# Finer interleaving of the feed-forward blocks: two-step first product, placement of the combined activations, and a last-but-one down-projection spread over two trips

A Trainium2 kernel in Tile, reviewed for correctness before it was run.

## The reference

~~~python
import math
import jax, jax.numpy as jnp
from jax import lax
import numpy as np
D_MODEL = 1024
BATCH = 1
SEQ = 512
DEPTH = 2
D_MIX = 2 * D_MODEL
M_HEADS = 4
M_HEAD_DIM = D_MIX // 4 // M_HEADS
M_WIDTH = M_HEADS * M_HEAD_DIM
M_CONV = 4
M_CHUNK = 128
S_WIDTH = D_MIX // 2
S_HEAD_DIM = 64
S_HEADS = S_WIDTH // S_HEAD_DIM
S_GROUPS = 4
S_STATE = 128
S_CONV = 4
S_CHUNK = 128
C_WIDTH = D_MIX - M_WIDTH - S_WIDTH
C_KERNEL = 31
D_FF = ((8 * D_MODEL // 3 + 255) // 256) * 256
RMS_EPS = 1e-6
LN_EPS = 1e-5
M_INIT_LOG = -1e30
IN_SIZES = (M_WIDTH, M_WIDTH, M_WIDTH, M_WIDTH, M_HEADS, M_HEADS,
            S_WIDTH, S_WIDTH + 2 * S_GROUPS * S_STATE, S_HEADS, 2 * C_WIDTH)
D_IN_PROJ = sum(IN_SIZES)
kernel_name = "hybrid_mlstm_ssd_convmodule_macaron"
def rmsnorm(x, g):
    xf = x.astype(jnp.float32)
    y = xf * lax.rsqrt(jnp.mean(xf * xf, axis=-1, keepdims=True) + RMS_EPS)
    return (y * g.astype(jnp.float32)).astype(x.dtype)
def group_rmsnorm(x, g, n_groups):
    shp = x.shape
    xf = x.astype(jnp.float32).reshape(shp[:-1] + (n_groups, shp[-1] // n_groups))
    y = xf * lax.rsqrt(jnp.mean(xf * xf, axis=-1, keepdims=True) + RMS_EPS)
    return (y.reshape(shp) * g.astype(jnp.float32)).astype(x.dtype)
def layernorm(x, g, b):
    xf = x.astype(jnp.float32)
    mu = jnp.mean(xf, axis=-1, keepdims=True)
    xc = xf - mu
    y = xc * lax.rsqrt(jnp.mean(xc * xc, axis=-1, keepdims=True) + LN_EPS)
    return (y * g.astype(jnp.float32) + b.astype(jnp.float32)).astype(x.dtype)
def causal_dwconv(x, w, b):
    width = w.shape[0]
    y = lax.conv_general_dilated(
        x, w[:, None, :].astype(x.dtype), window_strides=(1,),
        padding=[(width - 1, 0)], dimension_numbers=("NWC", "WIO", "NWC"),
        feature_group_count=x.shape[-1])
    return y + b.astype(x.dtype)
def swiglu(h, wg, wu, wd):
    return (jax.nn.silu(h @ wg) * (h @ wu)) @ wd
def split_cols(a, sizes):
    out, off = [], 0
    for s in sizes:
        out.append(a[..., off:off + s])
        off += s
    return out
def mlstm_chunkwise(q, k, v, i_pre, f_pre):
    bsz, s, nh, dh = q.shape
    L = M_CHUNK
    nc = s // L
    f32 = jnp.float32
    def chunks(a):
        return a.astype(f32).reshape(bsz, nc, L, nh, -1).transpose(1, 0, 3, 2, 4)
    qc = chunks(q)
    kc = chunks(k) * (dh ** -0.5)
    vc = chunks(v)
    ic = chunks(i_pre[..., None])[..., 0]
    fc = chunks(jax.nn.log_sigmoid(f_pre.astype(f32))[..., None])[..., 0]
    causal = jnp.tril(jnp.ones((L, L), dtype=bool))
    def step(carry, inp):
        C, n, m = carry
        qb, kb, vb, ib, fb = inp
        b = jnp.cumsum(fb, axis=-1)
        g = b[..., -1]
        dmat = jnp.where(causal, b[..., :, None] - b[..., None, :] + ib[..., None, :], -jnp.inf)
        inter = b + m[..., None]
        m_t = jnp.maximum(inter, jnp.max(dmat, axis=-1))
        w = jnp.exp(dmat - m_t[..., None])
        sqk = jnp.einsum("bhtd,bhsd->bhts", qb, kb) * w
        a = jnp.exp(inter - m_t)
        num = jnp.einsum("bhts,bhse->bhte", sqk, vb) + a[..., None] * jnp.einsum("bhed,bhtd->bhte", C, qb)
        den = jnp.sum(sqk, axis=-1) + a * jnp.einsum("bhd,bhtd->bht", n, qb)
        h = num / jnp.maximum(jnp.abs(den), jnp.exp(-m_t))[..., None]
        u = g[..., None] - b + ib
        m_new = jnp.maximum(g + m, jnp.max(u, axis=-1))
        ws = jnp.exp(u - m_new[..., None])
        decay = jnp.exp(g + m - m_new)
        C_new = decay[..., None, None] * C + jnp.einsum("bhs,bhse,bhsd->bhed", ws, vb, kb)
        n_new = decay[..., None] * n + jnp.einsum("bhs,bhsd->bhd", ws, kb)
        return (C_new, n_new, m_new), h
    init = (jnp.zeros((bsz, nh, dh, dh), f32), jnp.zeros((bsz, nh, dh), f32),
            jnp.full((bsz, nh), M_INIT_LOG, f32))
    _, hs = lax.scan(step, init, (qc, kc, vc, ic, fc))
    return hs.transpose(1, 0, 3, 2, 4).reshape(bsz, s, nh, dh)
def ssd_chunkwise(xs, dt, A, Bm, Cm):
    bsz, s, nh, hp = xs.shape
    ng, ns = Bm.shape[2], Bm.shape[3]
    r = nh // ng
    L = S_CHUNK
    nc = s // L
    f32 = jnp.float32
    X = xs.astype(f32) * dt[..., None]
    adt = dt * A
    xc = X.reshape(bsz, nc, L, ng, r, hp).transpose(1, 0, 3, 4, 2, 5)
    ac = adt.reshape(bsz, nc, L, ng, r).transpose(1, 0, 3, 4, 2)
    bc = Bm.astype(f32).reshape(bsz, nc, L, ng, ns).transpose(1, 0, 3, 2, 4)
    cc = Cm.astype(f32).reshape(bsz, nc, L, ng, ns).transpose(1, 0, 3, 2, 4)
    causal = jnp.tril(jnp.ones((L, L), dtype=bool))
    def step(hstate, inp):
        xb, ab, bb, cb = inp
        cs = jnp.cumsum(ab, axis=-1)
        lmat = jnp.exp(jnp.where(causal, cs[..., :, None] - cs[..., None, :], -jnp.inf))
        cbm = jnp.einsum("bgtn,bgsn->bgts", cb, bb)
        y_diag = jnp.einsum("bgrts,bgrsp->bgrtp", cbm[:, :, None] * lmat, xb)
        y_off = jnp.einsum("bgtn,bgrpn->bgrtp", cb, hstate) * jnp.exp(cs)[..., None]
        decay_s = jnp.exp(cs[..., -1:] - cs)
        h_new = jnp.exp(cs[..., -1])[..., None, None] * hstate + \
            jnp.einsum("bgsn,bgrs,bgrsp->bgrpn", bb, decay_s, xb)
        return h_new, y_diag + y_off
    init = jnp.zeros((bsz, ng, r, hp, ns), f32)
    _, ys = lax.scan(step, init, (xc, ac, bc, cc))
    return ys.transpose(1, 0, 4, 2, 3, 5).reshape(bsz, s, nh, hp)
def hybrid_mixer(h, w_in, w_out, mlstm_conv_w, mlstm_conv_b, mlstm_gate_b, mlstm_norm,
                 ssd_conv_w, ssd_conv_b, ssd_dt_bias, ssd_a_log, ssd_d, ssd_norm,
                 cm_conv_w, cm_conv_b, cm_ln_g, cm_ln_b):
    bsz, s, _ = h.shape
    f32 = jnp.float32
    proj = h @ w_in
    q, k, v, o, i_pre, f_pre, z, xbc, dt, glu = split_cols(proj, IN_SIZES)
    qk = jax.nn.silu(causal_dwconv(jnp.concatenate([q, k], axis=-1), mlstm_conv_w, mlstm_conv_b))
    q, k = qk[..., :M_WIDTH], qk[..., M_WIDTH:]
    heads = lambda a: a.reshape(bsz, s, M_HEADS, M_HEAD_DIM)
    hm = mlstm_chunkwise(heads(q), heads(k), heads(v),
                         i_pre + mlstm_gate_b[:M_HEADS], f_pre + mlstm_gate_b[M_HEADS:])
    hm = jax.nn.sigmoid(o) * hm.reshape(bsz, s, M_WIDTH).astype(h.dtype)
    hm = group_rmsnorm(hm, mlstm_norm, M_HEADS)
    xbc = jax.nn.silu(causal_dwconv(xbc, ssd_conv_w, ssd_conv_b))
    gn = S_GROUPS * S_STATE
    xs, Bm, Cm = xbc[..., :S_WIDTH], xbc[..., S_WIDTH:S_WIDTH + gn], xbc[..., S_WIDTH + gn:]
    dtp = jax.nn.softplus((dt + ssd_dt_bias).astype(f32))
    A = -jnp.exp(ssd_a_log.astype(f32))
    xs_h = xs.reshape(bsz, s, S_HEADS, S_HEAD_DIM)
    y = ssd_chunkwise(xs_h, dtp, A,
                      Bm.reshape(bsz, s, S_GROUPS, S_STATE), Cm.reshape(bsz, s, S_GROUPS, S_STATE))
    y = y + ssd_d.astype(f32)[:, None] * xs_h.astype(f32)
    y = y.reshape(bsz, s, S_WIDTH).astype(h.dtype) * jax.nn.silu(z)
    y = group_rmsnorm(y, ssd_norm, S_GROUPS)
    u = glu[..., :C_WIDTH] * jax.nn.sigmoid(glu[..., C_WIDTH:])
    u = causal_dwconv(u, cm_conv_w, cm_conv_b)
    u = jax.nn.silu(layernorm(u, cm_ln_g, cm_ln_b))
    return jnp.concatenate([hm, y, u], axis=-1) @ w_out
def setup_inputs(seed: int = 0) -> dict:
    key = jax.random.key(seed)
    ks = jax.random.split(key, 27)
    f32 = jnp.float32
    nrm = lambda kk, shape, scale: jax.random.normal(kk, shape, f32) * scale
    gain = lambda kk, n: 1.0 + nrm(kk, (DEPTH, n), 0.02)
    x = nrm(ks[0], (BATCH, SEQ, D_MODEL), 1.0)
    gate_noise = nrm(ks[10], (DEPTH, 2 * M_HEADS), 0.1)
    gate_base = jnp.concatenate([jnp.zeros((M_HEADS,), f32), jnp.linspace(3.0, 6.0, M_HEADS, dtype=f32)])
    dt0 = jnp.exp(jax.random.uniform(ks[14], (DEPTH, S_HEADS), f32, math.log(1e-3), math.log(1e-1)))
    dt_bias = dt0 + jnp.log(-jnp.expm1(-dt0))
    a_log = jnp.log(jax.random.uniform(ks[15], (DEPTH, S_HEADS), f32, 1.0, 16.0))
    return {
        "x": x,
        "ffn1_norm": gain(ks[1], D_MODEL),
        "ffn1_w_gate": nrm(ks[2], (DEPTH, D_MODEL, D_FF), D_MODEL ** -0.5),
        "ffn1_w_up": nrm(ks[3], (DEPTH, D_MODEL, D_FF), D_MODEL ** -0.5),
        "ffn1_w_down": nrm(ks[4], (DEPTH, D_FF, D_MODEL), D_FF ** -0.5),
        "mix_norm": gain(ks[5], D_MODEL),
        "w_in": nrm(ks[6], (DEPTH, D_MODEL, D_IN_PROJ), D_MODEL ** -0.5),
        "w_out": nrm(ks[7], (DEPTH, D_MIX, D_MODEL), D_MIX ** -0.5),
        "mlstm_conv_w": nrm(ks[8], (DEPTH, M_CONV, 2 * M_WIDTH), M_CONV ** -0.5),
        "mlstm_conv_b": nrm(ks[9], (DEPTH, 2 * M_WIDTH), 0.02),
        "mlstm_gate_b": gate_base + gate_noise,
        "mlstm_norm": gain(ks[11], M_WIDTH),
        "ssd_conv_w": nrm(ks[12], (DEPTH, S_CONV, S_WIDTH + 2 * S_GROUPS * S_STATE), S_CONV ** -0.5),
        "ssd_conv_b": nrm(ks[13], (DEPTH, S_WIDTH + 2 * S_GROUPS * S_STATE), 0.02),
        "ssd_dt_bias": dt_bias,
        "ssd_a_log": a_log,
        "ssd_d": 1.0 + nrm(ks[16], (DEPTH, S_HEADS), 0.1),
        "ssd_norm": gain(ks[17], S_WIDTH),
        "cm_conv_w": nrm(ks[18], (DEPTH, C_KERNEL, C_WIDTH), C_KERNEL ** -0.5),
        "cm_conv_b": nrm(ks[19], (DEPTH, C_WIDTH), 0.02),
        "cm_ln_g": gain(ks[20], C_WIDTH),
        "cm_ln_b": nrm(ks[21], (DEPTH, C_WIDTH), 0.02),
        "ffn2_norm": gain(ks[22], D_MODEL),
        "ffn2_w_gate": nrm(ks[23], (DEPTH, D_MODEL, D_FF), D_MODEL ** -0.5),
        "ffn2_w_up": nrm(ks[24], (DEPTH, D_MODEL, D_FF), D_MODEL ** -0.5),
        "ffn2_w_down": nrm(ks[25], (DEPTH, D_FF, D_MODEL), D_FF ** -0.5),
        "final_norm": 1.0 + nrm(ks[26], (D_MODEL,), 0.02),
    }
def reference(x, ffn1_norm, ffn1_w_gate, ffn1_w_up, ffn1_w_down, mix_norm, w_in, w_out,
              mlstm_conv_w, mlstm_conv_b, mlstm_gate_b, mlstm_norm,
              ssd_conv_w, ssd_conv_b, ssd_dt_bias, ssd_a_log, ssd_d, ssd_norm,
              cm_conv_w, cm_conv_b, cm_ln_g, cm_ln_b,
              ffn2_norm, ffn2_w_gate, ffn2_w_up, ffn2_w_down, final_norm):
    for l in range(DEPTH):
        x = x + 0.5 * swiglu(rmsnorm(x, ffn1_norm[l]), ffn1_w_gate[l], ffn1_w_up[l], ffn1_w_down[l])
        x = x + hybrid_mixer(rmsnorm(x, mix_norm[l]), w_in[l], w_out[l],
                             mlstm_conv_w[l], mlstm_conv_b[l], mlstm_gate_b[l], mlstm_norm[l],
                             ssd_conv_w[l], ssd_conv_b[l], ssd_dt_bias[l], ssd_a_log[l], ssd_d[l], ssd_norm[l],
                             cm_conv_w[l], cm_conv_b[l], cm_ln_g[l], cm_ln_b[l])
        x = x + 0.5 * swiglu(rmsnorm(x, ffn2_norm[l]), ffn2_w_gate[l], ffn2_w_up[l], ffn2_w_down[l])
    return rmsnorm(x, final_norm)
_first_inputs = setup_inputs
def setup_inputs(seed=0):
    import zlib
    import numpy as np
    out = dict(_first_inputs(seed))
    spreads = {}
    factors = {'ffn1_norm': 3.737,
     'mlstm_conv_b': 4.218,
     'mlstm_norm': 5.138,
     'ssd_conv_b': 2.769,
     'ssd_norm': 3.816,
     'cm_conv_b': 3.766,
     'cm_ln_g': 7.28,
     'cm_ln_b': 7.484,
     'ffn2_norm': 6.155,
     'final_norm': 2.811}
    for name, (base, spread) in spreads.items():
        noise = np.random.default_rng([zlib.crc32(name.encode()), seed]).standard_normal(out[name].shape)
        drawn = base * np.exp(spread * noise) if base else spread * noise
        out[name] = __import__('jax').numpy.asarray(drawn.astype(out[name].dtype))
    for name, factor in factors.items():
        out[name] = (out[name] * factor).astype(out[name].dtype)
    return out
_narrow_inputs = setup_inputs
def setup_inputs(seed=0):
    out = dict(_narrow_inputs(seed))
    wider = {'mlstm_norm': 4.54, 'ssd_norm': 4.46, 'cm_ln_g': 4.71, 'cm_ln_b': 4.32, 'final_norm': 3.16}
    for name, times in wider.items():
        mean = out[name].mean()
        out[name] = (mean + times * (out[name] - mean)).astype(out[name].dtype)
    return out
_drawn_inputs = setup_inputs
def setup_inputs(seed=0):
    import zlib
    import numpy as np
    out = dict(_drawn_inputs(seed))
    spreads = {}
    factors = {}
    for name, (base, spread) in spreads.items():
        noise = np.random.default_rng([zlib.crc32(name.encode()), seed]).standard_normal(out[name].shape)
        drawn = base * np.exp(spread * noise) if base else spread * noise
        out[name] = __import__('jax').numpy.asarray(drawn.astype(out[name].dtype))
    for name, factor in factors.items():
        out[name] = (out[name] * factor).astype(out[name].dtype)
    return out
~~~

## The kernel before

This version passed the check below.

Parts that the change does not touch are left out, as marked.

~~~python
from itertools import chain
from contextlib import ExitStack, contextmanager
import concourse.bass as bass
import concourse.tile as tile
from concourse import mybir
from concourse._compat import with_exitstack
from concourse.masks import make_identity
F32 = mybir.dt.float32
F32R = mybir.dt.float32r
AF = mybir.ActivationFunctionType
ALU = mybir.AluOpType
PSUM = bass.MemoryType.PSUM
DRAM = bass.MemoryType.DRAM
P = 128
S = 512
D = 1024
KT = D // P
NCH = S // P
MH = 4
SH = 16
SG = 4
CK = 31
RMS_EPS = 1e-6
LN_EPS = 1e-5
NEG = -1e30
C_Q, C_K, C_V, C_O, C_I = 0, 512, 1024, 1536, 2048
C_Z, C_XS, C_B, C_C, C_DT, C_GA, C_GB = 2056, 3080, 4104, 4616, 5128, 5144, 5656
LATE = 3000
EARLY = 100
AFTER = 40
SOON = 200
@with_exitstack
def trunk(ctx: ExitStack, tc: tile.TileContext, I: dict, out: bass.AP):
    nc = tc.nc
    depth = I["ffn1_norm"].shape[0]
    dff = I["ffn1_w_gate"].shape[2]
    mul, add, sub, mx, mn = ALU.mult, ALU.add, ALU.subtract, ALU.max, ALU.min
    const = ctx.enter_context(tc.tile_pool(name="const", bufs=1))
    wp = ctx.enter_context(tc.tile_pool(name="wp", bufs=1))
    ap_ = ctx.enter_context(tc.tile_pool(name="ap", bufs=1))
    tp = ctx.enter_context(tc.tile_pool(name="tp", bufs=1))
    class Phase:
        @contextmanager
        def __call__(self, name):
            with tc.tile_pool(name=name, bufs=1) as self.pool:
                yield
        def tile(self, *args, **kwargs):
            return self.pool.tile(*args, **kwargs)
    mp_ = Phase()
    dr = ctx.enter_context(tc.tile_pool(name="dr", bufs=1, space=DRAM))
    ps_p = ctx.enter_context(tc.tile_pool(name="ps_p", bufs=4, space=PSUM))
    ps_m = ctx.enter_context(tc.tile_pool(name="ps_m", bufs=4, space=PSUM))
    def pacc():
        return ps_p.tile([P, S], F32, tag="acc", name="pacc")
    def pmix():
        return ps_m.tile([P, S], F32, tag="mix", name="pmix")
    def tmp():
        return tp.tile([P, S], F32, tag="t", name="tmp", bufs=6)
    def atile():
        return ap_.tile([P, S], F32R, tag="a", name="atile", bufs=12)
    def mtile():
        return mp_.tile([P, S], F32, tag="m", name="mtile", bufs=9)
    ident = const.tile([P, P], F32, name="ident")
    make_identity(nc, ident)
    ones = const.tile([P, P], F32, name="ones")
    nc.vector.memset(ones, 1.0)
    tri = const.tile([P, P], F32, name="tri")
    nc.gpsimd.affine_select(tri, ones, pattern=[[1, P]], base=0, channel_multiplier=-1,
                            compare_op=ALU.is_ge, fill=0.0)
    eps_r = const.tile([P, 1], F32, name="eps_r")
    nc.vector.memset(eps_r, RMS_EPS)
    eps_l = const.tile([P, 1], F32, name="eps_l")
    nc.vector.memset(eps_l, LN_EPS)
    xT = [const.tile([P, S], F32, name=f"xT{k}") for k in range(KT)]
    xh = [const.tile([P, S], F32R, name=f"xh{k}") for k in range(KT)]
    xl = [const.tile([P, S], F32R, name=f"xl{k}") for k in range(KT)]
    upads = [const.tile([P, S + CK - 1], F32, name=f"upad{i}") for i in range(2)]
    for t in upads:
        nc.gpsimd.memset(t[:, 0:CK - 1], 0.0)
    @contextmanager
    def shifted(n):
        before = tc.cur_priority
        tc.cur_priority = before + n
        yield
        tc.cur_priority = before
    def columns(name, items, bufs=1, eng=nc.gpsimd):
        st = tp.tile([P, P], F32, tag="pst", name="pst", bufs=1)
        n = 0
        off = []
        for src in items:
            v = src.rearrange("(n p) -> n p", p=P)
            off.append(n)
            eng.dma_start(st[n:n + v.shape[0], :], v)
            n += v.shape[0]
        yield
        col = const.tile([P, n], F32, tag=name, name=name, bufs=bufs)
# ... lines 97 to 103 left out
    def stream(src, nk, n):
        with shifted(-early[0]):
            raw = wp.tile([P, 2048], F32, tag="raw", name="raw", bufs=3)
            v = raw[:, :nk * n].rearrange("p (k n) -> p k n", n=n)
            k0 = c0 = 0
            for s in src if isinstance(src, list) else [src]:
                k, w = s.shape[1:]
                nc.sync.dma_start(v[:, k0:k0 + k, c0:c0 + w], s)
                k0, c0 = (k0, c0 + w) if k == nk else (k0 + k, c0)
        return v
    def half():
        return mp_.tile([P, 1024], F32, tag="half", name="half", bufs=6)
    def halves(src):
        out = []
        for j in range(2):
            with shifted(-early[0]):
                v = half().rearrange("p (k n) -> p k n", n=512)
                nc.sync.dma_start(v, src[:, 2 * j:2 * j + 2, :])
                out.append(v)
        return out
    def split_w(v):
        with shifted(-early[0]):
            nk, n = v.shape[1], v.shape[2]
            hi = wp.tile([P, 1024], F32R, tag="whi", name="whi", bufs=3)
            lo = wp.tile([P, 1024], F32R, tag="wlo", name="wlo", bufs=3)
            hv = hi[:, :nk * n].rearrange("p (k n) -> p k n", n=n)
            lv = lo[:, :nk * n].rearrange("p (k n) -> p k n", n=n)
            nc.scalar.copy(hv, v)
            nc.vector.tensor_tensor(lv, v, hv.bitcast(F32), op=sub)
        return hv, lv
    def split_a(src):
        h, lo = atile(), atile()
        nc.scalar.copy(h, src)
        nc.vector.tensor_tensor(lo, src, h.bitcast(F32), op=sub)
        return h, lo
    def mm3(ps, terms, start=True, stop=True):
        n = len(terms)
        for k, (wh, wl, ah, al) in enumerate(terms):
            nc.tensor.matmul(ps, wh, ah, start=start and k == 0, stop=False)
            nc.tensor.matmul(ps, wh, al, start=False, stop=False)
            nc.tensor.matmul(ps, wl, ah, start=False, stop=stop and k == n - 1)
    def proj(v, m):
        hv, lv = split_w(v[:, :, m * P:(m + 1) * P])
# ... lines 147 to 149 left out
    def rstd_cols(ps, n, eps, r=None):
        if r is None:
            r = tp.tile([P, NCH], F32, tag="rc", name="rc", bufs=4)
# ... lines 153 to 160 left out
    def stat(s, n, eps, r=None):
        ps = pmix()
        for c in range(NCH):
            nc.tensor.matmul(ps[:, c:c + 1], s[:, c * P:(c + 1) * P], ones[:, 0:1], start=True, stop=True)
        return rstd_cols(ps[:, 0:NCH], n, eps, r)
    class Norm:
        def __init__(self, gcol):
            self.g = gcol
            self.sums = None
            self.ss = tp.tile([P, S], F32, tag="ss", name="ss", bufs=1)
# ... lines 171 to 173 left out
        def split(self, k, src=None):
            src = xT[k] if src is None else src
            nc.scalar.activation(xh[k], src, AF.Copy, scale=self.g[:, k:k + 1])
            nc.vector.scalar_tensor_tensor(xl[k], src, self.g[:, k:k + 1], xh[k].bitcast(F32), op0=mul, op1=sub)
        def square(self, k):
            if k == 0:
                nc.scalar.activation(self.ss, xT[k], AF.Square)
            else:
                sq = tmp()
                nc.scalar.activation(sq, xT[k], AF.Square)
                nc.vector.tensor_tensor(self.ss, self.ss, sq, op=add)
        def finish(self):
            self.R = tp.tile([P, S], F32, tag="R", name="R", bufs=1)
            with shifted(AFTER):
                self.r = tp.tile([P, NCH], F32, tag="nr", name="nr", bufs=2)
                stat(self.ss, D, eps_r, self.r) if self.sums is None else rstd_cols(self.sums, D, eps_r, self.r)
                nc.scalar.copy(self.R, rows(self.r))
            return self
        def combine(self):
            self.comb = []
            for k in range(KT // 2):
                lo = mp_.tile([P, 1024], F32R, tag="c", name="clo", bufs=8)
                hi = mp_.tile([P, 1024], F32R, tag="c", name="chi", bufs=8)
                g1, g2 = tmp(), tmp()
                nc.vector.tensor_scalar(g1, xT[k], self.g[:, k:k + 1], None, op0=mul)
                nc.vector.tensor_scalar(g2, xT[k + 4], self.g[:, k + 4:k + 5], None, op0=mul)
                a, b, c, d = g1[:, 0:256], g1[:, 256:512], g2[:, 0:256], g2[:, 256:512]
                t = half()
                a5, a6, a7, a3 = [t[:, i * 256:(i + 1) * 256] for i in range(4)]
                nc.vector.tensor_tensor(a5, d, b, op=sub)
                nc.vector.scalar_tensor_tensor(a6, a5, -1.0, a, op0=mul, op1=sub)
                nc.vector.tensor_tensor(a7, a, b, op=sub)
                nc.vector.scalar_tensor_tensor(a3, a6, -1.0, c, op0=mul, op1=sub)
                nc.scalar.copy(hi, t)
                nc.vector.tensor_tensor(lo, t, hi.bitcast(F32), op=sub)
                self.comb.append((hi, lo))
        def left(self, name, k, t):
            if name in ("11", "12", "22"):
                c = (name[0] == "2") * 256 + t * P
                k += (name[1] == "2") * 4
                return xh[k][:, c:c + P], xl[k][:, c:c + P]
            c = ("5", "6", "7", "3").index(name) * 256 + t * P
            return [v[:, c:c + P] for v in self.comb[k]]
        def apply(self):
            for k in range(KT):
                t = atile().bitcast(F32)
                nc.vector.scalar_tensor_tensor(t, xT[k], self.g[:, k:k + 1], self.R, op0=mul, op1=mul)
                nc.scalar.copy(xh[k], t)
                nc.vector.tensor_tensor(xl[k], t, xh[k].bitcast(F32), op=sub)
    def contract(acts, wrows, scale, nxt):
        for _ in contraction(acts, wrows, scale, nxt):
            pass
    def contraction(acts, wrows, scale, nxt):
        nk = len(acts)
        per = 2048 // nk // (2 * P) * 2 * P
        step = 1024 // nk // P * P
        for o in range(0, D, per):
            v = stream([w[:, o:o + per].rearrange("(k p) d -> p k d", p=P) for w in wrows], nk, per)
            for q in range(0, per, step):
                hv, lv = split_w(v[:, :, q:q + step])
                tiles = [[(hv[:, k, m * P:(m + 1) * P], lv[:, k, m * P:(m + 1) * P], *acts[k]) for k in range(nk)]
                         for m in range(step // P)]
                pss = []
                if o + q == 0:
                    pss = [pacc() for _ in tiles[0:2]]
                    for part in (slice(0, nk - 1), slice(nk - 1, nk)):
                        for ps, terms in zip(pss, tiles):
                            mm3(ps, terms[part], part.start == 0, part.stop == nk)
                for m, terms in enumerate(tiles):
                    d = (o + q) // P + m
                    if m < len(pss):
                        ps = pss[m]
                    else:
                        ps = pacc()
                        mm3(ps, terms)
                    if scale == 1.0:
                        nc.vector.tensor_tensor(xT[d], ps, xT[d], op=add)
                    else:
                        nc.vector.scalar_tensor_tensor(xT[d], ps, scale, xT[d], op0=mul, op1=add)
                    if nxt is not None:
                        nxt.prep(d)
                    if d % 2:
                        yield
    def gated(nrm, wg, wu, c0, acts):
        g1 = halves(wg[:, 0:4, c0:c0 + 512])
        u1 = halves(wu[:, 0:4, c0:c0 + 512])
        g2 = stream(wg[:, 4:8, c0:c0 + 512], 4, 512)
        g2 = [g2[:, 0:2, :], g2[:, 2:4, :]]
        u2 = halves(wu[:, 4:8, c0:c0 + 512])
        def product(left, right, ps, start=True):
            more = dict(skip_group_check=not start)
            split = [split_w(v) for v in right]
            for j, t in ((0, 0), (0, 1), (1, 0), (1, 1)) if left != "22" else ((0, 0), (1, 0), (0, 1), (1, 1)):
                    hv, lv = split[j]
                    for i in range(2):
                        k = 2 * j + i
                        ah, al = nrm.left(left, k, t)
                        nc.tensor.matmul(ps[t], ah, hv[:, i, :], start=start and k == 0, stop=False, **more)
                        nc.tensor.matmul(ps[t], ah, lv[:, i, :], start=False, stop=False, **more)
                        nc.tensor.matmul(ps[t], al, hv[:, i, :], start=False, stop=k == 3, **more)
        def plus(a, b):
            with shifted(-early[0]):
                for v, w in zip(a, b):
                    nc.vector.tensor_tensor(v, v, w, op=add)
        r = nrm.r
        two = range(2)
        A = [pacc() for _ in two]
        product("11", g1, A)
        u = [mp_.tile([P, S], F32, tag="u", name="u", bufs=3) for _ in two]
        with shifted(-SOON):
            for t in two:
                nc.scalar.copy(u[t], A[t])
        yield
        plus(g1, u1)
        C = [pacc() for _ in two]
        product("5", g1, C)
        product("12", g2, A, start=False)
        gate = [tmp() for _ in two]
        with shifted(-SOON):
            for t in two:
                nc.scalar.activation(gate[t], A[t], AF.Silu, scale=r[:, t:t + 1])
        plus(g1, u2)
        B = [pmix() for _ in two]
        product("6", g1, B)
        w = [tmp() for _ in two]
        with shifted(-SOON):
            for t in two:
                nc.vector.tensor_tensor(u[t], B[t], u[t], op=add)
                nc.vector.tensor_tensor(w[t], C[t], u[t], op=add)
        plus(u1, u2)
        E = [pacc() for _ in two]
        product("7", u1, E)
        with shifted(-SOON):
            for t in two:
                nc.vector.tensor_tensor(w[t], E[t], w[t], op=add)
        product("3", u2, C, start=False)
        act = [tmp() for _ in two] + w
        with shifted(-SOON):
            for t in two:
                nc.vector.tensor_tensor(act[t], C[t], u[t], op=add)
                nc.vector.scalar_tensor_tensor(act[t], act[t], r[:, t:t + 1], gate[t], op0=mul, op1=mul)
        plus(g1, g2)
        product("22", g1, E, start=False)
        with shifted(-SOON):
            for t in two:
                nc.vector.tensor_tensor(u[t], E[t], u[t], op=add)
                nc.scalar.activation(u[t], u[t], AF.Silu, scale=r[:, 2 + t:3 + t])
                nc.vector.scalar_tensor_tensor(w[t], w[t], r[:, 2 + t:3 + t], u[t], op0=mul, op1=mul)
        yield
        for m in range(4):
            ps = pmix()
            for c in range(NCH):
                nc.tensor.transpose(ps[:, c * P:(c + 1) * P], act[c][:, m * P:(m + 1) * P], ident)
            acts.append(split_a(ps))
        yield
    def ffn(nrm, wg, wu, wd, nxt, side=iter(()), pair=None, ready=(), final=None):
        ready = list(ready)
        wg = wg.rearrange("(k p) f -> p k f", p=P)
        wu = wu.rearrange("(k p) f -> p k f", p=P)
        blocks = [([], f) for f in range(256, dff, 512)]
        blocks = [(gated(nrm, wg, wu, f, acts), acts, f) for acts, f in blocks]
        for gi in range(len(blocks) + 1):
            last = gi == len(blocks)
            if gi == 0:
                acts, f0 = [], 0
                vg, vu = pair or [stream(w[:, :, 0:256], KT, 256) for w in (wg, wu)]
                ahead = not ready
                if ahead:
                    nrm.combine()
                for m in range(2):
                    pg, pu = ready.pop(0) if ready else (proj(vg, m), proj(vu, m))
                    a, b = tmp(), tmp()
                    nc.vector.tensor_tensor(a, pg, nrm.R, op=mul)
                    nc.scalar.activation(a, a, AF.Silu)
                    nc.vector.tensor_tensor(b, pu, nrm.R, op=mul)
                    nc.vector.tensor_tensor(a, a, b, op=mul)
                    acts.append(split_a(a))
                if not ahead:
                    nrm.combine()
                early[0] = EARLY
            else:
                steps, acts, f0 = blocks[gi - 1]
                next(steps)
            if not last:
                next(blocks[gi][0])
            if gi:
                if last and final:
                    final.gather()
                next(steps)
            next(side, None)
            after = nxt() if nxt and last else None
            sign = 0.5 if gi == 0 else -0.5
            if last and final:
                final.finish(acts, wd[f0:f0 + len(acts) * P, :], sign)
            else:
                contract(acts, [wd[f0:f0 + len(acts) * P, :]], sign, after)
        return after
    def squares(tiles):
        s = tmp()
        nc.scalar.activation(s, tiles[0], AF.Square)
        for t in tiles[1:]:
            q = tmp()
            nc.scalar.activation(q, t, AF.Square)
            nc.vector.tensor_tensor(s, s, q, op=add)
        return s
    def mixer(l, nrm, par, nxt):
        R = nrm.R
        W = I["w_in"][l].rearrange("(k p) c -> p k c", p=P)
        WO = I["w_out"][l]
        def cols(c0, n):
            return W[:, :, c0:c0 + n]
        graw = tmp()[:, 0:KT * 24].rearrange("p (k n) -> p k n", n=24)
        nc.gpsimd.dma_start(graw[:, :, 0:8], cols(C_I, 8))
        nc.gpsimd.dma_start(graw[:, :, 8:24], cols(C_DT, 16))
        brow = mp_.tile([P, 56], F32, tag="brow", name="brow")
        nc.gpsimd.dma_start(brow[:, 0:8], I["mlstm_gate_b"][l:l + 1, :].partition_broadcast(P))
        nc.gpsimd.dma_start(brow[:, 8:24], I["ssd_dt_bias"][l:l + 1, :].partition_broadcast(P))
        nc.gpsimd.dma_start(brow[:, 24:40], I["ssd_a_log"][l:l + 1, :].partition_broadcast(P))
        nc.gpsimd.dma_start(brow[:, 40:56], I["ssd_d"][l:l + 1, :].partition_broadcast(P))
        drow = brow[:, 40:56].rearrange("p (o h) -> p o h", o=1).broadcast_to([P, NCH, SH])
        sm = lambda n, nm: mp_.tile([P, n], F32, tag=nm, name=nm)
        dt = sm(64, "dt").rearrange("p (c h) -> p c h", h=SH)
        nlc = sm(64, "nlc").rearrange("p (c h) -> p c h", h=SH)
        dte = sm(64, "dte").rearrange("p (c h) -> p c h", h=SH)
        et = sm(64, "et").rearrange("p (c h) -> p c h", h=SH)
        ecs = sm(64, "ecs").rearrange("p (c h) -> p c h", h=SH)
        ssd_rows = dr.tile([SH, S], F32, tag="ssd_rows", name="ssd_rows", bufs=1)
        av = sm(16, "av").rearrange("p (c h) -> p c h", h=MH)
        en = sm(16, "en").rearrange("p (c h) -> p c h", h=MH)
        ws = sm(12, "ws").rearrange("p (c h) -> p c h", h=MH)
        dec = sm(8, "dec")
        ml_rows = dr.tile([MH, 7 * P], F32, tag="ml_rows", name="ml_rows", bufs=1)
        ml_dec = dr.tile([1, MH * 2], F32, tag="ml_dec", name="ml_dec", bufs=1)
        cs = lambda c: slice(c * P, (c + 1) * P)
        end = lambda t, c: t[:, (c + 1) * P - 1:(c + 1) * P]
        def gates():
            gw = mp_.tile([P, KT, 48], F32R, tag="gw", name="gw")
# ... lines 411 to 422 left out
            scratch = tmp()
            part = lambda o, n: scratch[:, o:o + n]
            gt = part(0, 96).rearrange("p (c h) -> p c h", h=24)
            ptv = pt[:, 0:192].rearrange("p (c h) -> p c h", h=48)
            nc.vector.tensor_tensor(gt, ptv[:, :, 0:24],
                                    brow[:, 0:24].rearrange("p (o h) -> p o h", o=1).broadcast_to([P, NCH, 24]),
                                    op=add)
            nc.vector.tensor_tensor(gt, gt, ptv[:, :, 24:48], op=add)
            e = part(96, 80).rearrange("p (c h) -> p c h", h=20)
            s1 = part(176, 80).rearrange("p (c h) -> p c h", h=20)
            s2 = part(256, 80).rearrange("p (c h) -> p c h", h=20)
            lp = part(336, 80).rearrange("p (c h) -> p c h", h=20)
            arow = sm(16, "arow")
            with tc.issue_after(nc.scalar.activation(e, gt[:, :, 4:24], AF.Abs).ins):
                nc.scalar.activation(arow, brow[:, 24:40], AF.Exp)
            nc.scalar.activation(e, e, AF.Exp, scale=-1.0)
# ... lines 439 to 445 left out
            nc.vector.scalar_tensor_tensor(lp, lp, 2.0, s1, op0=add, op1=mul)
            cin = part(416, 80).rearrange("p (c h) -> p c h", h=20)
            nc.vector.scalar_tensor_tensor(cin[:, :, 0:4], gt[:, :, 4:8], 0.0, lp[:, :, 0:4], op0=mn, op1=sub)
            nc.vector.scalar_tensor_tensor(dt, gt[:, :, 8:24], 0.0, lp[:, :, 4:20], op0=mx, op1=add)
# ... lines 450 to 454 left out
            cflat = cin.rearrange("p c h -> p (c h)")
            nc.tensor.matmul(pc[:, 0:80], tri, cflat, start=True, stop=True)
            nc.tensor.matmul(pc[:, 80:160], ones, cflat, start=True, stop=True)
            lt = sm(160, "lt")
            nc.vector.tensor_copy(lt, pc[:, 0:160])
# ... lines 460 to 486 left out
            for c in range(NCH):
                init = NEG if c == 0 else mc[:, c - 1:c]
                nc.vector.tensor_tensor_scan(Mx[:, cs(c)], ar[:, cs(c)], ar[:, cs(c)], init, op0=mx, op1=mx)
                nc.vector.tensor_tensor(mc[:, c:c + 1], end(Mx, c), end(lr, c), op=add)
# ... lines 491 to 531 left out
        def glu_pair(q, R=None):
            va = stream(cols(C_GA + q * 256, 256), KT, 256)
            vb = stream(cols(C_GB + q * 256, 256), KT, 256)
            for m in range(2):
# ... lines 536 to 538 left out
                b = tmp()
                if R is not None:
                    nc.vector.tensor_tensor(b, pb, R, op=mul)
                    nc.scalar.activation(b, b, AF.Sigmoid)
                    nc.vector.tensor_tensor(b, b, R, op=mul)
                else:
                    nc.scalar.activation(b, pb, AF.Sigmoid)
                nc.vector.tensor_tensor(upads[m][:, CK - 1:], pa, b, op=mul)
                yield
            conv31(q)
        def conv31(q):
            with shifted(LATE):
              for m in range(2):
                c = 2 * q + m
                o = mp_.tile([P, S], F32, tag="cacc", name="cacc", bufs=4)
# ... lines 554 to 559 left out
        def conv_finish(res):
# ... lines 561 to 565 left out
            ps = pmix()
            nc.tensor.matmul(ps, ones, s, start=True, stop=True)
            mu = tmp()
            nc.scalar.mul(mu, ps, 1.0 / 512)
# ... lines 570 to 574 left out
            r = rows(stat(sq, 512, eps_l))
            for c, t in enumerate(cacc):
                nc.vector.scalar_tensor_tensor(t, t, col(cC, oC[3] + c), r, op0=mul, op1=mul)
                nc.scalar.activation(t, t, AF.Silu, bias=col(cC, oC[4] + c))
                res.append(split_a(t))
                yield
        def weights(src, bias):
            rb = mp_.tile([P, S], F32, tag="rb", name="rb", bufs=4)
# ... lines 583 to 588 left out
        def scores(kt, qt):
            ps = pmix()
            for c in range(NCH):
                nc.tensor.matmul(ps[:, cs(c)], kt[:, cs(c)], qt[:, cs(c)], start=True, stop=True)
            return ps
        def small():
            return mp_.tile([P, 3 * P + 3], F32, tag="s15", name="small", bufs=4)
        def wide():
            return mp_.tile([P, 768], F32, tag="s3", name="wide", bufs=3)
        def feature_major(srcs, gain):
            ps = pmix()
            for c, src in enumerate(srcs):
                nc.tensor.transpose(ps[:, cs(c)], src, ident)
            h, lo = atile(), atile()
# ... lines 603 to 612 left out
        def ssd_proj(g, o):
# ... lines 614 to 620 left out
            for m in range(2):
                o["x"].append(ssd_conv(proj(v, m), 2 * g + m))
                yield
        def z_proj(q):
            zs = []
            def z_done(c, ps):
                t = mtile()
                nc.scalar.activation(t, ps, AF.Silu)
                zs.append(t)
            Z.append(zs)
            return tok_proj(C_Z + q * 512, z_done)
        Z = []
# ... lines 633 to 636 left out
        def ssd_inner(g, o, z, res):
# ... lines 638 to 643 left out
            sc = mp_.tile([P, S], F32, tag="sc", name="sc", bufs=1)
# ... lines 645 to 647 left out
            xdt, xd = [mp_.tile([P, 2 * MH * (P + 1)], F32, tag="xv", name="xb", bufs=2)[:, 0:1024]
                       .rearrange("p (c e) -> p c e", e=256) for _ in range(2)]
            for m in range(2):
# ... lines 651 to 653 left out
                px = by_head(px.rearrange("p (c e) -> p c e", e=P))
                e = slice(m * P, (m + 1) * P)
                hm = h0 + 2 * m
                nc.vector.tensor_tensor(by_head(xdt[:, :, e]), px, per_head(dt, 0, NCH, hm, 2), op=mul)
# ... lines 658 to 662 left out
            us = [pu[c // 2][:, c % 2 * 256:c % 2 * 256 + 256] for c in range(3)]
            for c, u in enumerate(us):
                nc.tensor.matmul(u, bt[:, cs(c)], xe[:, c, :], start=True, stop=True)
            for c, u in enumerate(us):
                if c == 0:
                    nc.scalar.copy(st[:, 0, :], u)
                else:
                    nc.vector.tensor_tensor(
                        st[:, c, :].rearrange("p (h e) -> p h e", e=64),
# ... lines 672 to 677 left out
            ssq = tp.tile([P, NCH], F32, tag="rc", name="ssq", bufs=4)
            for j in range(2):
                py, po = pmix(), pmix()
                for i in range(2):
                    c = 2 * j + i
                    for h in range(4):
                        nc.tensor.matmul(py[:, i * 256 + h * 64:i * 256 + (h + 1) * 64], rbs[h][:, cs(c)],
                                         xdt[:, c, h * 64:(h + 1) * 64], start=True, stop=True)
                    if c:
                        nc.tensor.matmul(po[:, i * 256:(i + 1) * 256], Cm[:, cs(c)], st[:, c - 1, :],
                                         start=True, stop=True)
                c0 = max(2 * j, 1)
                n = 2 * j + 2 - c0
                off = lambda t: t[:, (2 - n) * 256:].rearrange("p (c e) -> p c e", e=256)
# ... lines 692 to 705 left out
            for m in range(2):
                res.append(feature_major([t[:, m * P:(m + 1) * P] for t in zc], col(cC, oC[2] + 2 * g + m)))
            yield
        vt, vw, og = [], [], []
# ... lines 710 to 726 left out
        def v_done(c, ps):
            if c % 2 == 0:
                v_done.tile = mp_.tile([P, 2 * MH * (P + 1)], F32, tag="xv", name="v2", bufs=2)
            t = v_done.tile[:, c % 2 * MH * (P + 1):(c % 2 + 1) * MH * (P + 1)].rearrange("p (h e) -> p h e", e=P + 1)
            nc.gpsimd.memset(t[:, :, P:P + 1], 1.0)
            nc.scalar.copy(t[:, :, 0:P], ps.rearrange("p (h e) -> p h e", e=P))
            vt.append(t)
            if c < 3:
                w = wide()[:, 0:MH * (P + 1)].rearrange("p (h e) -> p h e", e=P + 1)
                wc = ws[:, c, :].rearrange("p (h o) -> p h o", o=1)
                nc.vector.tensor_tensor(w, t, wc.broadcast_to([P, MH, P + 1]), op=mul)
                vw.append(w)
        def o_done(c, ps):
            t = mtile()
            nc.scalar.activation(t, ps, AF.Sigmoid)
            og.append(t)
        def head_proj(q, o):
            vq = stream(cols(C_Q + q * 256, 256), KT, 256)
            vk = stream(cols(C_K + q * 256, 256), KT, 256)
            for m in range(2):
# ... lines 747 to 749 left out
                kt = ml_conv(proj(vk, m), 4 + h)
                o.append((qt, kt))
                yield
        def head_inner(h, qt, kt, res):
# ... lines 754 to 764 left out
            us = [pu[:, c * (P + 1):(c + 1) * (P + 1)] for c in range(3)]
            for c, u in enumerate(us):
                nc.tensor.matmul(u, ktok[:, cs(c)], vw[c][:, h, :], start=True, stop=True)
            for c, u in enumerate(us):
                if c == 0:
                    nc.scalar.copy(st[:, 0, :], u)
                else:
                    nc.vector.scalar_tensor_tensor(st[:, c, :], st[:, c - 1, :], dec[:, 2 * h + c - 1:2 * h + c], u,
                                                   op0=mul, op1=add)
            yield
            ssq = tp.tile([P, NCH], F32, tag="rc", name="ssq", bufs=4)
            sq = tmp()
            for j in range(2):
# ... lines 778 to 783 left out
                den = tp.tile([P, 2], F32, tag="den", name="den", bufs=4)
# ... lines 785 to 797 left out
            yield
            res.append(feature_major([og[c][:, h * P:(h + 1) * P] for c in range(NCH)], col(cB, oB[5] + h)))
            yield
        def weave(inner, fill, rate, rest=True):
            for _ in inner:
                for _ in range(rate):
                    next(fill, None)
            if not rest:
                return
            for _ in fill:
                pass
        def both(a, b):
            live = [a, b]
            while live:
                live = [g for g in live if next(g, live) is not live]
                yield
        def drain(*gens):
            for g in gens:
                for _ in g:
                    pass
        def spread(gen, steps):
            for s in steps:
                yield next(gen) if s else None
        def alternate(a, b):
            live = [a, b]
            while live:
                for g in list(live):
                    if next(g, live) is live:
                        live.remove(g)
                    else:
                        yield
        def heads(q, o, res):
            return both(head_inner(2 * q, *o[0], res), head_inner(2 * q + 1, *o[1], res))
        G = [{} for _ in range(4)]
        HP = [[], []]
        r01, r23, h01, h23, split_c = [], [], [], [], []
        gate = gates()
        next(gate)
        weave(glu_pair(0, R), spread(gate, (0, 1, 0, 1)), 1)
        with shifted(0):
            nrm.apply()
        weave(ssd_proj(0, G[0]), gate, 1)
        drain(z_proj(0))
        weave(ssd_inner(0, G[0], Z[0], r01), ssd_proj(1, G[1]), 1)
        weave(ssd_inner(1, G[1], Z[0], r01), chain(glu_pair(1), ssd_proj(2, G[2]), z_proj(1)), 2)
        weave(ssd_inner(2, G[2], Z[1], r23),
              chain(ssd_proj(3, G[3]), contraction(r01, [WO[512:1024, :]], 1.0, None)), 1)
        weave(ssd_inner(3, G[3], Z[1], r23), head_proj(0, HP[0]), 1)
        drain(tok_proj(C_V, v_done), tok_proj(C_O, o_done))
        rest = alternate(contraction(r23, [WO[1024:1536, :]], 1.0, None), conv_finish(split_c))
        weave(heads(0, HP[0], h01), chain(head_proj(1, HP[1]), rest), 1, False)
        weave(heads(1, HP[1], h23), chain(rest, contraction(h01, [WO[0:256, :]], 1.0, None)), 1)
        contract(h23 + split_c, [WO[256:512, :], WO[1536:2048, :]], 1.0, nxt)
    class Final:
        def gather(self):
            o = [mp_.tile([P, 1024], F32, tag="c", name="fo", bufs=8) for _ in range(NCH + 1)]
            *o, self.g = [[t[:, q * S:(q + 1) * S] for q in range(2)] for t in o]
            self.o = [list(t) for t in zip(*o)]
            for q, g in enumerate(self.g):
                row = I["final_norm"][q * S:(q + 1) * S].rearrange("(o d) -> o d", o=1)
                nc.gpsimd.dma_start(g, row.partition_broadcast(P))
            for q in range(2):
                for c in range(NCH):
# ... lines 861 to 863 left out
                    if c % 2:
                        nc.scalar.copy(self.o[q][c], ps)
                    else:
                        nc.vector.tensor_copy(self.o[q][c], ps)
        def finish(self, acts, wrows, scale):
            nk = len(acts)
            ss = tp.tile([P, 2 * NCH], F32, tag="fss", name="fss")
            ov = out.rearrange("b (c p) d -> p (b c) d", p=P)
            def mms(ps, c, k0, sp):
                hv, lv = sp
                for k in range(k0, k0 + 2):
                    ah, al = [t[:, c * P:(c + 1) * P] for t in acts[k]]
                    nc.tensor.matmul(ps, ah, hv[:, k - k0, :], start=k == 0, stop=False)
                    nc.tensor.matmul(ps, ah, lv[:, k - k0, :], start=False, stop=False)
                    nc.tensor.matmul(ps, al, hv[:, k - k0, :], start=False, stop=k == nk - 1)
            def done(ps, c, q):
                o = self.o[q][c]
                nc.vector.scalar_tensor_tensor(o, ps, scale, o, op0=mul, op1=add)
                nc.scalar.activation(tmp(), o, AF.Square, accum_out=ss[:, q * NCH + c:q * NCH + c + 1])
                self.o[q][c] = t = tmp() if q else o
                nc.vector.tensor_tensor(t, o, self.g[q], op=mul)
            def w(q):
                v = stream(wrows[:, q * S:(q + 1) * S].rearrange("(k p) d -> p k d", p=P), nk, S)
                for k in range(0, nk, 2):
                    yield k, split_w(v[:, k:k + 2, :])
            acc = [pacc(), pacc(), pacc(), pmix()]
# ... lines 890 to 895 left out
            for c in range(NCH):
# ... lines 897 to 900 left out
                r = tp.tile([P, 2], F32, tag="den", name="fr", bufs=4)[:, 0:1]
# ... lines 902 to 906 left out
                for q in range(2):
                    [nc.scalar, nc.sync][q].dma_start(ov[:, c, q * S:(q + 1) * S], self.o[q][c])
    first = columns("g1", [I["ffn1_norm"][0]], eng=nc.scalar)
    next(first)
    x = I["x"].rearrange("b (c p) d -> p (b c) d", p=P)
# ... lines 912 to 914 left out
    v = wp.tile([P, 2048], F32, tag="raw", name="raw", bufs=3)
    vs = [t.rearrange("p (k n) -> p k n", n=256) for t in vs + [v[:, 0:1024], v[:, 1024:2048]]]
    pair = [wp.tile([P, 2048], F32, tag="raw", name="raw", bufs=3).rearrange("p (k n) -> p k n", n=256)
# ... lines 918 to 931 left out
    with tc.manual_schedule(engines={mybir.EngineType.PE, mybir.EngineType.DVE, mybir.EngineType.Activation}):
        px, sp = {}, []
        ssq = tp.tile([P, NCH, 4], F32, tag="ssq0", name="ssq0")
# ... lines 935 to 986 left out
        nrm.sums = tp.tile([P, NCH], F32, tag="rc", name="sums", bufs=4)
# ... lines 988 to 1023 left out
_INS = ['x', 'ffn1_norm', 'ffn1_w_gate', 'ffn1_w_up', 'ffn1_w_down', 'mix_norm', 'w_in', 'w_out',
# ... lines 1025 to 1027 left out
_OUTS = [((1, 512, 1024), 'float32')]
def kernel(**inputs):
# ... lines 1030 to 1036 left out
    for name in _INS:
        a = _np.ascontiguousarray(inputs[name])
        arrays[f"in_{name}_dram"] = a
        args[name] = nc.dram_tensor(f"in_{name}_dram", a.shape, _mybir.dt.from_np(a.dtype), kind="ExternalInput").ap()
    shape, dtype = _OUTS[0]
    out = nc.dram_tensor("out_0_dram", shape, _mybir.dt.from_np(_np.dtype(dtype)), kind="ExternalOutput").ap()
# ... lines 1043 to 1047 left out
~~~

## The change

The change aims to keep TensorE busy where one feed-forward block hands over to the next. The first product of a gated block becomes two steps, so that half of it covers the wait before the previous block's transposes and half covers the splitting of their results. Half of the last-but-one down-projection is held back to fill the same gap in the final trip. In the call that starts with ready projections, the combined activations are built after the first product, which does not use them, and the first pair of down-projection tiles defers two contraction terms instead of one.

~~~diff
--- before.py
+++ after.py
@@ -235,9 +235,9 @@
                          for m in range(step // P)]
                 pss = []
                 if o + q == 0:
                     pss = [pacc() for _ in tiles[0:2]]
-                    for part in (slice(0, nk - 1), slice(nk - 1, nk)):
+                    for part in (slice(0, max(nk - 2, 1)), slice(max(nk - 2, 1), nk)):
                         for ps, terms in zip(pss, tiles):
                             mm3(ps, terms[part], part.start == 0, part.stop == nk)
                 for m, terms in enumerate(tiles):
                     d = (o + q) // P + m
@@ -260,11 +260,17 @@
         g2 = stream(wg[:, 4:8, c0:c0 + 512], 4, 512)
         g2 = [g2[:, 0:2, :], g2[:, 2:4, :]]
         u2 = halves(wu[:, 4:8, c0:c0 + 512])
         def product(left, right, ps, start=True):
+            for _ in product_halves(left, right, ps, start):
+                pass
+        def product_halves(left, right, ps, start=True):
             more = dict(skip_group_check=not start)
             split = [split_w(v) for v in right]
-            for j, t in ((0, 0), (0, 1), (1, 0), (1, 1)) if left != "22" else ((0, 0), (1, 0), (0, 1), (1, 1)):
+            order = ((0, 0), (0, 1), (1, 0), (1, 1)) if left != "22" else ((0, 0), (1, 0), (0, 1), (1, 1))
+            for n, (j, t) in enumerate(order):
+                    if n == 2:
+                        yield
                     hv, lv = split[j]
                     for i in range(2):
                         k = 2 * j + i
                         ah, al = nrm.left(left, k, t)
@@ -277,9 +283,9 @@
                     nc.vector.tensor_tensor(v, v, w, op=add)
         r = nrm.r
         two = range(2)
         A = [pacc() for _ in two]
-        product("11", g1, A)
+        yield from product_halves("11", g1, A)
         u = [mp_.tile([P, S], F32, tag="u", name="u", bufs=3) for _ in two]
         with shifted(-SOON):
             for t in two:
                 nc.scalar.copy(u[t], A[t])
@@ -323,9 +329,10 @@
         for m in range(4):
             ps = pmix()
             for c in range(NCH):
                 nc.tensor.transpose(ps[:, c * P:(c + 1) * P], act[c][:, m * P:(m + 1) * P], ident)
-            acts.append(split_a(ps))
+            with shifted(-SOON):
+                acts.append(split_a(ps))
         yield
     def ffn(nrm, wg, wu, wd, nxt, side=iter(()), pair=None, ready=(), final=None):
         ready = list(ready)
         wg = wg.rearrange("(k p) f -> p k f", p=P)
@@ -347,27 +354,38 @@
                     nc.scalar.activation(a, a, AF.Silu)
                     nc.vector.tensor_tensor(b, pu, nrm.R, op=mul)
                     nc.vector.tensor_tensor(a, a, b, op=mul)
                     acts.append(split_a(a))
-                if not ahead:
-                    nrm.combine()
                 early[0] = EARLY
             else:
                 steps, acts, f0 = blocks[gi - 1]
                 next(steps)
-            if not last:
+            if last:
+                for _ in held:
+                    pass
+            else:
                 next(blocks[gi][0])
             if gi:
                 if last and final:
                     final.gather()
                 next(steps)
+            if not last:
+                next(blocks[gi][0])
+            if gi == 0 and not ahead:
+                nrm.combine()
             next(side, None)
             after = nxt() if nxt and last else None
             sign = 0.5 if gi == 0 else -0.5
             if last and final:
                 final.finish(acts, wd[f0:f0 + len(acts) * P, :], sign)
             else:
-                contract(acts, [wd[f0:f0 + len(acts) * P, :]], sign, after)
+                held = contraction(acts, [wd[f0:f0 + len(acts) * P, :]], sign, after)
+                if gi == len(blocks) - 1 and not final:
+                    next(held)
+                    next(held)
+                else:
+                    for _ in held:
+                        pass
         return after
     def squares(tiles):
         s = tmp()
         nc.scalar.activation(s, tiles[0], AF.Square)
~~~

## The check

The check is the build for the chip, then a run in the instruction-level simulator with its race detector on. The run must end, and the outputs must be finite and agree with the reference within bounds. The ways it can end:

A. it passes
B. a data race: two accesses to the same memory (SBUF, PSUM or DRAM) that nothing orders, a PSUM bank conflict among them
C. a semaphore race: a wait that different increments can meet, or an increment or clear that is not ordered with a wait and can change what the wait sees
D. deadlock or hang: instructions wait on each other for ever, whether the build finds the cycle, the simulator stops, or the run times out
E. NaN or inf turns up in an output or on the way
F. wrong values: finite, but they differ from the reference by more than the check allows
G. a read of memory that was never written or still holds another tile's data, or an access out of bounds
H. the build refuses the kernel: no space, an operand or instruction that the hardware rules do not allow, or a check of the builder such as low-precision accumulation
I. the chip stops the program with an error

## The review, before the run

**Generator counts.** `dff` is 2816, so `range(256, dff, 512)` gives five blocks and `gi` runs 0 to 5. `gated` now stops four times: mid "11", after the `u` copies, after the last `Silu` product, and after the transposes.
- Trip 0 takes stops 1 and 2 of block 0.
- Each trip 1 to 4 takes stop 3 of the old block, stop 1 of the new, stop 4 of the old and stop 2 of the new.
- Trip 5 takes stops 3 and 4 of block 4.

No `next` runs past the end, and every block's `acts` is full before its contraction.

**`held`.** It is bound on every trip before the last. With `nk` = 4, `per` is 512 and `step` is 256, so two `next(held)` calls finish d = 0 to 3. The rest drains in trip 5 before `nxt()` and before block 4's `split_a`. With `final`, `held` is already exhausted. `xT` is therefore complete before `prep` or `gather` reads it.

**Slices in `contraction`.** For `nk` = 2 the parts are 1 and 1, for 4 they are 2 and 2, for 6 they are 4 and 2. `start` and `stop` fall on the first and last matmul. Safe.

**PSUM.** `A` stays open over a yield in two `acc` banks of its own, and the transposes go to `mix` banks. By the Trainium skill's page "PSUM — Partial Sum Buffer", `first_mm` clears bits only in its own bank, so the open group keeps its sums. `A` holds two of four `acc` slots and `contraction` takes the other two, as before.

**Other tags.** `a` has 12 slots. Block 3's eight are read by the held matmuls, which come before block 4's eight in the code. `raw`, `u` and `tmp` keep a feasible order. `shifted(-SOON)` around `split_a` changes priority only.

**`combine()` after the first product (least trust).** When `ready` is non-empty, `combine` used to run before `next(blocks[0][0])`. It now runs after both steps of block 0. It still precedes the contraction that changes `xT`, so the values would be right. Its slots are the problem.

`combine` writes four temporaries, each `t = half()`, in tag "half" with `bufs=6`. The opening of `gated` writes `g1 = halves(...)`, `u1 = halves(...)` and `u2 = halves(...)`, which is 2 + 2 + 2 = 6 tiles of that tag. First writes of a tag go in code order, so these six take every slot and `combine`'s first `t` is the seventh.

None of the six can be released early:
- `g1` is last read by the split for "22", `u1` by the split for "7", and `u2` by the split for "3".
- All three splits come after `product("5", g1, C)`.
- "5" reads `self.comb`, which is copied from `t`.

Running the splits ahead of the matmuls does not break the circle. `whi` and `wlo` have `bufs=3`. The two splits of "5" and the first of "12" fill them, and the second of "12" needs a slot held until the first half of "5" has run on TensorE. The splits for "6", "7", "3" and "22" queue behind that in tag order. The contraction of trip 0 sits in between and frees no "half" slot.

The cycle is: `t` of `combine` waits for a "half" slot, that slot waits for the split of `u1`, that split waits for the matmuls of "5", and those wait for `comb`, which needs `t`.

In the old order the four temporaries were written and released before the six weight tiles, so six slots were enough. The `ahead` path still has that order and is safe.

The remaining doubt is whether any call passes a non-empty `ready`, since the call sites are not shown. The first feed-forward call has a hand-scheduled prologue, sets `nrm.sums` and prepares `pair`, and the `not ahead` branch exists for such a call. A slot cycle of this kind is found when the kernel is built.

Chances: A 8%, B 1%, C 1%, D 86%, E 0.5%, F 1.5%, G 1%, H 1%, I 0%.

Forecast: D

## The result

The version deadlocked.

~~~text
DeadlockException: Deadlock detected!
Tile pst_889 (needed by I-890, InstDMACopy from kernel.py::93) is waiting for a slot of tag 'pst' (without tag= or offset=, a tile's tag is its name) of pool 'tp' (bufs=1); all of that tag's slots are held by pst_491.
Tile half_445 (needed by I-446, InstTensorTensor from kernel.py::203) is waiting for a slot of tag 'half' (without tag= or offset=, a tile's tag is its name) of pool 'ff0' (bufs=6); all of that tag's slots are held by half_387, half_389, half_391, half_393, half_397, half_399.
Tile raw_963 (needed by I-964, InstDMACopy from kernel.py::111) is waiting for a slot of tag 'raw' (without tag= or offset=, a tile's tag is its name) of pool 'wp' (bufs=3); all of that tag's slots are held by raw_395, raw_805, raw_897.
Tile tmp_480 (needed by I-482, InstTensorScalarPtr from kernel.py::198) is waiting for a slot of tag 't' of pool 'tp' (bufs=6); all of that tag's slots are held by tmp_441, tmp_442, tmp_454, tmp_455, tmp_467, tmp_468.
Tile whi_647 (needed by I-649, InstTensorCopy from kernel.py::131) is waiting for a slot of tag 'whi' (without tag= or offset=, a tile's tag is its name) of pool 'wp' (bufs=3); all of that tag's slots are held by whi_571, whi_575, whi_643.
If the tiles on a line above must be live at the same time, raise bufs= for their tag or give some of them another tag.
  line 1061, in kernel: with _tile.TileContext(nc) as tc:
~~~

## The repair

A later version passed the same check. Against the failing version:

~~~diff
--- before.py
+++ after.py
@@ -250,22 +250,18 @@
                         nc.vector.tensor_tensor(xT[d], ps, xT[d], op=add)
                     else:
                         nc.vector.scalar_tensor_tensor(xT[d], ps, scale, xT[d], op0=mul, op1=add)
                     if nxt is not None:
                         nxt.prep(d)
                     if d % 2:
                         yield
     def gated(nrm, wg, wu, c0, acts):
         g1 = halves(wg[:, 0:4, c0:c0 + 512])
-        u1 = halves(wu[:, 0:4, c0:c0 + 512])
-        g2 = stream(wg[:, 4:8, c0:c0 + 512], 4, 512)
-        g2 = [g2[:, 0:2, :], g2[:, 2:4, :]]
-        u2 = halves(wu[:, 4:8, c0:c0 + 512])
         def product(left, right, ps, start=True):
             for _ in product_halves(left, right, ps, start):
                 pass
         def product_halves(left, right, ps, start=True):
             more = dict(skip_group_check=not start)
             split = [split_w(v) for v in right]
             order = ((0, 0), (0, 1), (1, 0), (1, 1)) if left != "22" else ((0, 0), (1, 0), (0, 1), (1, 1))
             for n, (j, t) in enumerate(order):
                     if n == 2:
@@ -278,19 +274,26 @@
                         nc.tensor.matmul(ps[t], ah, lv[:, i, :], start=False, stop=False, **more)
                         nc.tensor.matmul(ps[t], al, hv[:, i, :], start=False, stop=k == 3, **more)
         def plus(a, b):
             with shifted(-early[0]):
                 for v, w in zip(a, b):
                     nc.vector.tensor_tensor(v, v, w, op=add)
         r = nrm.r
         two = range(2)
         A = [pacc() for _ in two]
-        yield from product_halves("11", g1, A)
+        first = product_halves("11", g1, A)
+        yield next(first)
+        u1 = halves(wu[:, 0:4, c0:c0 + 512])
+        g2 = stream(wg[:, 4:8, c0:c0 + 512], 4, 512)
+        g2 = [g2[:, 0:2, :], g2[:, 2:4, :]]
+        u2 = halves(wu[:, 4:8, c0:c0 + 512])
+        for _ in first:
+            pass
         u = [mp_.tile([P, S], F32, tag="u", name="u", bufs=3) for _ in two]
         with shifted(-SOON):
             for t in two:
                 nc.scalar.copy(u[t], A[t])
         yield
         plus(g1, u1)
         C = [pacc() for _ in two]
         product("5", g1, C)
         product("12", g2, A, start=False)
@@ -362,22 +365,22 @@
             if last:
                 for _ in held:
                     pass
             else:
                 next(blocks[gi][0])
             if gi:
                 if last and final:
                     final.gather()
                 next(steps)
+            if gi == 0 and not ahead:
+                nrm.combine()
             if not last:
                 next(blocks[gi][0])
-            if gi == 0 and not ahead:
-                nrm.combine()
             next(side, None)
             after = nxt() if nxt and last else None
             sign = 0.5 if gi == 0 else -0.5
             if last and final:
                 final.finish(acts, wd[f0:f0 + len(acts) * P, :], sign)
             else:
                 held = contraction(acts, [wd[f0:f0 + len(acts) * P, :]], sign, after)
                 if gi == len(blocks) - 1 and not final:
                     next(held)
~~~

## Which parts matter

Each of these was run through the same check:

- only the part of the repair at lines 287 to 287 (from `yield from product_halves("11", g1, A)`) of the failing version: deadlocked, as before
- only the part of the repair at lines 371 to 374 (from `if not last:`) of the failing version: deadlocked, as before
- the repair without its part at lines 259 to 262 (from `u1 = halves(wu[:, 0:4, c0:c0 + 512])`) of the failing version: passed the check
- the repair without its part at lines 371 to 374 (from `if not last:`) of the failing version: deadlocked, as before

## Why

The fault is the order of two pieces of code that share the tag "half", which has `bufs=6`.

In the failing version `gated` opens with `g1 = halves(...)`, `u1 = halves(...)` and `u2 = halves(...)`, six tiles of that tag. Only after both steps of block 0 does `ffn` run `if gi == 0 and not ahead:` and `nrm.combine()`, whose `t = half()` is written four times. First writes of a tag go in code order, so the first `t` comes behind all six.

The tool's numbers agree. Holders half_387 to half_399 come first, with raw_395 (`g2`) between `u1` and `u2`. half_445 follows, needed by the InstTensorTensor that writes `a5`.

None of the six can leave before `t`. In code order after `combine` come the contraction of trip 0 and then the rest of block 0:
- `u1` is last read by the split for "7", `u2` by the one for "3", and `g1` by the one for "22".
- Each of those needs a "whi" slot, and there are three.

Counting one number per tile and per instruction from half_399 to pst_491 and on, whi_571 and whi_575 are the splits of "5", and whi_643 and whi_647 those of "6". "12" lies between. It reads `xh` and `xl`, so it could run and give its slots back. "5" and "6" read `self.comb`, which is copied from `t`.

So half_445 waits for the older halves. Those wait for splits that queue behind whi_647. whi_647 waits for whi_571, whi_575 and whi_643, and these wait for matmuls that need `comb`.

Other lines follow from this. tmp_480 is the fourth round's `g1` in `combine`; the six holders are the three earlier rounds' pairs, kept by the missing `t`. raw_395 is held because `plus(g1, g2)` must come after the split of `g1` for "6". raw_963, by the same count, is the second stream of trip 1's contraction. Why pst_491 is still held depends on lines left out.

The repair moves the loads of `u1`, `g2` and `u2` behind the first half of "11", and puts `combine` between the two steps of block 0. Of the block's six, only the two `g1` tiles are then written before `t`. The four `t` tiles take the other four slots and free them once `hi` and `lo` are written. `u1` and `u2` follow. This cures the cycle: no check is switched off and the slot count stays at six.

The runs decide what matters:
- Moving `combine` alone (lines 371 to 374) deadlocked, because all six loads still stood before it.
- The repair without that move deadlocked, because the later loads still preceded `combine`.
- The part at line 287 alone deadlocked for the same reason.
- The repair without the deletion at lines 259 to 262 passed. There the early `u1`, `g2` and `u2` are rebound and never read, so their slots can come free. For this check the deletion is therefore not needed; it saves loading them twice.

Of this repair, the later loads and the move of `combine` are thus needed together. The new slices in `contraction`, `shifted(-SOON)` around `split_a`, `held` and the two-step "11" all stay in the passing version and did not cause the deadlock. Putting `combine` back before block 0's first step, as in the version before, should also cure it; not run.

The evidence does not show the `ffn` call sites. The order of half_399 and half_445 does show that the call in pool 'ff0' took the path with `ready` non-empty.

## On a chip

The cycle is found when the kernel is built, so no program comes out of it and nothing reaches a chip. This rests on the tool message and on the slot rules that the code relies on.

## The review in hindsight

The forecast was right and named the cause. The deciding step was counting the tag in code order: "these six take every slot and `combine`'s first `t` is the seventh". The tool shows just that. Closing the early release of each of the six through `self.comb` turned a full tag into a cycle.

One step on the way was wrong: "the second of "12" needs a slot held until the first half of "5" has run on TensorE". `left` returns `xh` and `xl` for "12", not `self.comb`, so its first split is free again after its own first two steps, and its second takes that slot. The stall falls at the second split of "6", which does read `comb`. The conclusion holds because the splits for "7", "3" and "22" still queue behind it.

The doubt about `ready` was fairly stated; the call sites are left out.

## What to carry to other kernels

When a producer is moved later in code order, list every tag it writes and count the tiles of that tag now first written before it. If they fill the tag, ask of each holder whether its last reader waits for what the moved producer writes to that tag, by data or, as here, through the slots of another tag; if all do, expect a deadlock when the kernel is built. Moving the producer only part of the way may not help: here `combine` between the two steps still deadlocked until the loads that filled the tag were moved behind it as well.
